# A change to a kernel

A Trainium2 kernel in Tile for eight cores. Each change is traced through the code before it is run; then its result is given, and at the end why.

## The inputs

From the reference program:

~~~python
D_MODEL = 1024
BATCH = 1
SEQ = 512
DEPTH = 2
GRID_W = 64
CTX_LEN = 256
EPS = 1e-6
CONV_DIM = 512
CONV_WIDTH = 31
MLSTM_HEADS = 4
MLSTM_QK = 64
MLSTM_V = 128
MLSTM_CHUNK = 64
AB_SIZES = (CONV_DIM, CONV_DIM, MLSTM_HEADS * MLSTM_QK, MLSTM_HEADS * MLSTM_QK,
            MLSTM_HEADS * MLSTM_V, MLSTM_HEADS * MLSTM_V, 4 * MLSTM_HEADS)
AB_IN = sum(AB_SIZES)
AB_OUT = CONV_DIM + MLSTM_HEADS * MLSTM_V
MLA_HEADS = 16
MLA_Q_LORA = 512
MLA_KV_LORA = 256
MLA_NOPE = 64
MLA_ROPE = 32
MLA_V = 64
MLA_QK = MLA_NOPE + MLA_ROPE
MLA_IN = MLA_Q_LORA + MLA_KV_LORA + MLA_ROPE
ROPE_BASE = 10000.0
ATTN_BLOCK = 128
FFN_DIM = 2816
FFN_CONV_WIDTH = 3
kernel_name = 'hybrid_conformer_mlstm_mla_prefix_dit'
~~~

The reference program's inputs, by name, type and shape, before any split over the cores:

~~~text
x: bfloat16 [1, 512, 1024]
c: bfloat16 [1, 1024]
ctx: bfloat16 [1, 256, 1024]
c_ctx: bfloat16 [1024]
ada_w: bfloat16 [2, 1024, 6144]
ada_b: bfloat16 [2, 6144]
ab_w_in: bfloat16 [1, 1024, 2576]
ab_gate_bias: bfloat16 [1, 16]
ab_conv_w: bfloat16 [1, 31, 512]
ab_conv_b: bfloat16 [1, 512]
ab_ln_g: bfloat16 [1, 512]
ab_ln_b: bfloat16 [1, 512]
ab_head_gain: bfloat16 [1, 512]
ab_w_out: bfloat16 [1, 1024, 1024]
mla_w_in: bfloat16 [1, 1024, 800]
mla_q_norm: bfloat16 [1, 512]
mla_kv_norm: bfloat16 [1, 256]
mla_w_uq: bfloat16 [1, 512, 1536]
mla_w_ukv: bfloat16 [1, 256, 2048]
mla_q_gain: bfloat16 [1, 96]
mla_k_gain: bfloat16 [1, 96]
mla_w_out: bfloat16 [1, 1024, 1024]
ffn_w_in: bfloat16 [2, 1024, 5632]
ffn_conv_w: bfloat16 [2, 3, 2816]
ffn_conv_b: bfloat16 [2, 2816]
ffn_w_out: bfloat16 [2, 2816, 1024]
~~~

## The kernel

This version passes the check below. Parts that the changes do not touch are left out, as marked.

~~~python
from contextlib import ExitStack
import numpy as np
import ml_dtypes
import concourse.bass as bass
from concourse import mybir
from concourse.kernels.custom_comms import mesh
BF = mybir.dt.bfloat16
F32 = mybir.dt.float32
F16 = mybir.dt.float16
ACT = mybir.ActivationFunctionType
ALU = mybir.AluOpType
AX = mybir.AxisListType
GROUPS = [list(range(8))]
EPS = 1e-6
NEG = -1.0e30
MESH = ("core_a", "core_b", "hbm")
def input_shard_spec():
    return {
        "ffn_w_out": (None, MESH, None),
        "ffn_conv_w": (None, None, MESH),
        "ffn_conv_b": (None, MESH),
        "mla_w_uq": (None, None, MESH),
        "mla_w_ukv": (None, None, MESH),
        "ab_conv_w": (None, None, MESH),
        "ab_conv_b": (None, MESH),
    }
def _tables():
# ... lines 28 to 53 left out
    ], axis=2).astype(np.float32)
# ... lines 55 to 62 left out
    C = np.repeat(c.T, 2, axis=0).astype(np.float32)
    S = np.repeat(s.T, 2, axis=0).astype(np.float32)
# ... lines 65 to 74 left out
    R = np.zeros((96, 96), np.float32)
# ... lines 76 to 84 left out
def kernel(tc, ins, outs):
# ... lines 86 to 90 left out
    def nosync(later, earlier, why):
        tc.add_manual_dep(later.ins, earlier.ins.name, mybir.DependencyInfo(
            mybir.DependencyClass.NoSync, mybir.DependencyReason.DATA), reason=why)
    with tc.sbuf_pool(name="w", bufs=1) as wp, tc.sbuf_pool(name="wk", bufs=1) as wk, \
            tc.sbuf_pool(name="rot", bufs=2) as rot, ExitStack() as scope, tc.psum_pool(name="ps", bufs=4) as pp:
        def ps2(name="pp"):
            return pp.tile([128, 2, 512], F32, name=name, tag="pp")
# ... lines 98 to 100 left out
        def gate(dmas, after):
            tc.add_manual_dep(dmas.ins, after.ins.name, mybir.DependencyInfo(
                mybir.DependencyClass.Sync, mybir.DependencyReason.DATA), reason="load order")
        def collective(out, in_, stream=None, **kind):
            reducing = "reduce" in kind
            with tc.collective(replica_groups=GROUPS, shared_outs=[out], shared_ins=[in_] if reducing else [], sems=1, stream=stream) as cc:
                (recv,) = cc.sems
                inc = cc.remote_dma_broadcast_einops(out, in_, remote_sem=recv, **kind)
                trig = cc.last_trigger
                cc.wait_inc(recv, inc, acquire=[out], acquire_for_writing=[in_] if reducing else [])
            return trig
        chain = {"on": False, "last": None}
        def _strict(fn):
            def run(*a, **k):
                i = fn(*a, **k)
                if chain["on"]:
                    if chain["last"] is not None:
                        nosync(i, chain["last"], "tensor engine order")
                    chain["last"] = i
                return i
            return run
        matmul, transpose = _strict(nc.tensor.matmul), _strict(nc.tensor.transpose)
        xo = s1.tile([96, 1024], BF, name="xo")
        ld(out=xo[32:96, :], in_=ins["x"][0][bass.ds(pid * 64, 64), :])
        ld(out=xo[0:32, :], in_=ins["ctx"][0][bass.ds(pid * 32, 32), :])
        crow = wp.tile([16, 128], BF, name="crow")
        lda(out=crow[0:8, :], in_=ins["c"][0].rearrange("(k p) -> k p", p=128))
        lda(out=crow[8:16, :], in_=ins["c_ctx"][:].rearrange("(k p) -> k p", p=128))
        identb = wp.tile([128, 128], BF, name="identb")
        lda(out=identb[:], in_=tab["identb"][:, :])
        identh = wp.tile([128, 128], F16, name="identh")
        nc.vector.tensor_copy(identh[:], identb[:])
        ada01 = wp.tile([128, 8, 2, 128], BF, name="ada01")
        for ch in range(2):
            ld(out=ada01[:, :, ch, :], in_=ins["ada_w"][0].rearrange("(k p) n -> p k n", p=128)[:, :, bass.ds(pid * 128 + 1024 * ch, 128)])
        adab01 = wp.tile([1, 2, 128], BF, name="adab01")
        ld(out=adab01[:], in_=ins["ada_b"][0:1, :].rearrange("o (c n) -> o c n", n=1024)[:, 0:2, bass.ds(pid * 128, 128)])
        xc = s1.tile([96, 8, 128], BF, name="xc")
        ld(out=xc[32:96], in_=ins["x"][0].rearrange("(r t) n -> t r n", t=64)[:, :, bass.ds(pid * 128, 128)])
        ld(out=xc[0:32], in_=ins["ctx"][0].rearrange("(r t) n -> t r n", t=32)[:, :, bass.ds(pid * 128, 128)])
        wab = wp.tile([128, 8, 450], BF, name="wab")
        abw = ins["ab_w_in"][0].rearrange("(k p) n -> p k n", p=128)
        for dst, src, n in ((448, dirn * 8 + head + 2560, 1), (449, dirn * 8 + head + 2564, 1), (320, head * 128 + 1536, 128),
                            (192, head * 64 + 1024, 64), (256, head * 64 + 1280, 64)):
            ld(out=wab[:, :, dst:dst + n], in_=abw[:, :, bass.ds(src, n)])
        gbias = wp.tile([128, 2], BF, name="gbias")
        for i in range(2):
            ld(out=gbias[:, i:i + 1], in_=ins["ab_gate_bias"][0:1, bass.ds(dirn * 8 + head + 4 * i, 1)].to_broadcast([128, 1]))
        dirt = wp.tile([128, 328], F32, name="dirt")
        ld(out=dirt[:], in_=tab["dirtab"][bass.ds(dirn, 1), :, :].rearrange("o p n -> (o p) n"))
        identf = wp.tile([128, 128], F32, name="identf")
        ld(out=identf[:], in_=tab["identf"][:, :])
        cwrow = s1.tile([31, 2, 64], BF, name="cwrow")
# ... lines 154 to 156 left out
        W = {}
        def load_ffn(L):
            wi = wp.tile([128, 8, 2, 352], BF, name=f"fwi{L}", tag="fwi")
            wo = wp.tile([128, 3, 1024], BF, name=f"fwo{L}", tag="t8" if L else "fwo0")
            fwi.append(wi)
            fwo.append(wo)
            ds = []
            for g in range(2):
                ds.append(ld(out=wi[:, :, g, :], in_=ins["ffn_w_in"][L].rearrange("(k p) n -> p k n", p=128)[:, :, bass.ds(pid * 352 + 2816 * g, 352)]))
            ds.append(ld(out=wo[:, 0:2, :], in_=ins["ffn_w_out"][L][0:256, :].rearrange("(k p) n -> p k n", p=128)))
            ds.append(ld(out=wo[0:96, 2, :], in_=ins["ffn_w_out"][L][256:352, :]))
            return ds
        def load_g1(after):
# ... lines 170 to 172 left out
            big = wp.tile([128, 4, 512], BF, name="big")
            ds.append(ld(out=big[:].rearrange("p a b -> p (a b)"), in_=tab["bigmask"][bass.ds(dirn, 1), :, :].rearrange("o p n -> (o p) n")))
            ada0 = wp.tile([128, 8, 512], BF, name="ada0", tag="t8")
            ds.append(ld(out=ada0[:], in_=ins["ada_w"][0].rearrange("(k p) n -> p k n", p=128)[:, :, bass.ds(pid * 512 + 2048, 512)]))
            ada1 = wp.tile([128, 8, 768], BF, name="ada1", tag="t12")
            ds.append(ld(out=ada1[:], in_=ins["ada_w"][1].rearrange("(k p) n -> p k n", p=128)[:, :, bass.ds(pid * 768, 768)]))
            adab = wp.tile([1, 1280], BF, name="adab")
            ds.append(ld(out=adab[:, 0:512], in_=ins["ada_b"][0:1, bass.ds(pid * 512 + 2048, 512)]))
            ds.append(ld(out=adab[:, 512:1280], in_=ins["ada_b"][1:2, bass.ds(pid * 768, 768)]))
            abwo = wp.tile([128, 8, 1024], BF, name="abwo", tag="wo")
# ... lines 183 to 187 left out
        def load_g2(after):
            ds = []
            mwi = wp.tile([128, 8, 800], BF, name="mwi", tag="t12")
            ds.append(ld(out=mwi[:], in_=ins["mla_w_in"][0].rearrange("(k p) n -> p k n", p=128)))
            wqn = wp.tile([128, 4, 128], BF, name="wqn")
            wqr = wp.tile([128, 4, 96], BF, name="wqr")
            nc.gpsimd.memset(wqr[:], 0.0)
            wkn = wp.tile([128, 2, 128], BF, name="wkn")
            wv = wp.tile([128, 2, 128], BF, name="wv")
# ... lines 197 to 204 left out
            ropeq = wp.tile([96, 2, 512], F16, name="ropeq")
            ds.append(ld(out=ropeq[:], in_=tab["ropeq"][:, :, :]))
            ropek = wp.tile([96, 2, 96], F32, name="ropek")
            ds.append(ld(out=ropek[64:96, :, :], in_=tab["ropek"][bass.ds(pid, 1), :, :, :].rearrange("o p a b -> (o p) a b")))
            rT = wp.tile([96, 96], BF, name="rT")
            ds.append(ld(out=rT[:], in_=tab["rT"][:, :]))
            rT2 = wp.tile([96, 96], BF, name="rT2")
# ... lines 212 to 215 left out
        def load_g3(after):
            ds = []
            mwo = wp.tile([128, 8, 1024], BF, name="mwo", tag="wo")
            ds.append(ld(out=mwo[:], in_=ins["mla_w_out"][0].rearrange("(k p) n -> p k n", p=128)))
            for d in ds:
                gate(d, after)
            W.update(mwo=mwo)
        def load_g4(after):
            for d in load_ffn(1):
                gate(d, after)
        onesb = wp.tile([128, 128], BF, name="onesb")
        nc.vector.memset(onesb[:], 1.0)
        ones16 = wp.tile([64, 128], BF, name="ones16")
        nc.vector.memset(ones16[:], 16.0)
        half1 = wp.tile([128, 128], BF, name="half1")
# ... lines 231 to 233 left out
        onesf = wp.tile([128, 128], F32, name="onesf")
        nc.vector.memset(onesf[:], 1.0)
        epst = wp.tile([128, 1], F32, name="epst")
        nc.vector.memset(epst[:], EPS)
        lnsc = wp.tile([128, 1], F32, name="lnsc")
# ... lines 239 to 241 left out
        V = nc.vector
        def rstd(out, ssum, n, rows=128, bias=0.0):
            act(out, ssum, ACT.Ln, scale=1.0 / n, bias=epst[0:rows, :])
            return act(out, out, ACT.Exp, scale=-0.5, bias=bias)
        warmb = wp.tile([128, 512], BF, name="warmb")
        nc.gpsimd.memset(warmb[:], 0.0)
        def warm(n, rhs=None, w=512):
            p = ps2("warm")
            for i in range(n):
                matmul(p[:, i % 2, 0:w], lhsT=onesb[:], rhs=warmb[:] if rhs is None else rhs, start=True, stop=True)
        junk = s1.tile([96, 1024], BF, name="junk")
        rso_ = s1.tile([96, 1], F32, name="rs_own")
        act(junk[:], xo[:], ACT.Square, accum_out=rso_[:])
        rstd(rso_[:], rso_[:], 1024, rows=96)
        rsa = s1.tile([96, 8], F32, name="rsa")
        collective(rsa[:].rearrange("p (r o) -> p r o", o=1), rso_[:], repeat="R p f -> S p R f", stream="mods")
        cs = s1.tile([16, 128], F32, name="cs")
# ... lines 259 to 261 left out
        csb = s1.tile([16, 128], F16, name="csb")
        V.tensor_tensor(csb[:], cs[:], crow[:], op=ALU.mult)
        pt = pp.tile([128, 1024], F16, name="ptc", tag="pp")
        transpose(pt[:, 0:16], csb[:], identh[0:16, 0:16])
        scT = wp.tile([128, 2, 8], F16, name="scT")
# ... lines 267 to 272 left out
        mod0 = wp.tile([128, 2, 2], F32, name="mod0")
        V.tensor_copy(mod0[:, 0, :], pm[:, 0, 0:2])
        V.tensor_scalar(mod0[:, 1, :], pm[:, 0, 2:4], 1.0, None, op0=ALU.add)
        xn = s1.tile([96, 8, 128], F16, name="xn")
# ... lines 277 to 281 left out
        vrow = s1.tile([64, 128], BF, name="vrow")
# ... lines 283 to 294 left out
        VB = 21
        for L in range(2):
# ... lines 297 to 301 left out
        ptx = pp.tile([128, 8, 96], F16, name="ptx", tag="pp")
        for r in range(8):
            transpose(ptx[:, r, :], xn[:, r, :], identh[0:96, 0:96])
        h0 = s1.tile([128, 768], F16, name="h0")
        V.tensor_scalar(h0[:, 0:256].rearrange("p (r t) -> p r t", t=32), ptx[:, :, 0:32], mod0[:, 1, 1:2], mod0[:, 0, 1:2], op0=ALU.mult, op1=ALU.add)
        last_h = V.tensor_scalar(h0[:, 256:768].rearrange("p (r t) -> p r t", t=64), ptx[:, :, 32:96], mod0[:, 1, 0:1], mod0[:, 0, 0:1], op0=ALU.mult, op1=ALU.add)
        hT0 = wk.tile([128, 8, 768], F16, name="hT0", tag="A0")
# ... lines 309 to 312 left out
        def mod(L, c, s, w, f0=0, nf=8):
            return mods[:, L, 8 * c + f0:8 * c + f0 + nf, s].unsqueeze(2).to_broadcast([128, nf, w])
        chain["on"] = True
        def proj_lat(p, c0, n):
            for k in range(8):
                matmul(p[0:n, 0, :], lhsT=wab[:, k, c0:c0 + n], rhs=hT0[:, k, 256:768], start=k == 0, stop=k == 7)
        def proj_ctx(p, c0, n):
            for k in range(8):
                matmul(p[0:n, 1, 0:256], lhsT=wab[:, k, c0:c0 + n], rhs=hT0[:, k, 0:256], start=k == 0, stop=k == 7)
        def proj(c0, n):
            p = ps2()
            proj_lat(p, c0, n)
            proj_ctx(p, c0, n)
            return p
        warm(10)
        vt1 = s1.tile([128, 6, 129], F16, name="vt1")
        V.memset(vt1[:, :, 128:129], 1.0)
        gt = s1.tile([128, 6, 2], F32, name="gt")
        gb = s1.tile([128, 2], F32, name="gb")
# ... lines 332 to 342 left out
        ptw = pp.tile([128, 1024], BF, name="ptw", tag="pp")
        transpose(ptw[:, 0:31], cwrow[:].rearrange("k s c -> k (s c)"), identb[0:31, 0:31])
        wT = s1.tile([128, 16, 2], F32, name="wT")
# ... lines 346 to 350 left out
        cw = s1.tile([128, 16, 2, 64], BF, name="cw")
        dm = s1.tile([128, 64], BF, name="dm")
# ... lines 353 to 357 left out
        pto = pp.tile([128, 8, 96], BF, name="pto", tag="pp")
        for f in range(8):
            transpose(pto[:, f, :], xo[:, 128 * f:128 * f + 128], identb[0:96, 0:96])
        xT = wp.tile([128, 8, 96], F32, name="xT")
        V.tensor_copy(xT[:], pto[:])
        lf = s1.tile([128, 6], F32, name="lf")
        tmp6 = s1.tile([128, 6], F32, name="tmp6")
# ... lines 365 to 368 left out
        x36 = s1.tile([128, 6, 6], F32, name="x36")
        X6 = s1.tile([128, 6], F32, name="X6")
        V.tensor_tensor(x36[:], lf[:].unsqueeze(1).to_broadcast([128, 6, 6]), p01.rearrange("p (a b) -> p a b", a=6), op=ALU.mult)
        V.tensor_reduce(X6[:], x36[:], axis=AX.X, op=ALU.add)
        qT = s1.tile([64, 768], F16, name="qT")
        kT = s1.tile([64, 768], F16, name="kT")
# ... lines 375 to 381 left out
        Bc = s1.tile([128, 6], F32, name="Bc")
        V.tensor_copy(Bc[:], pB[:, 0, 0:6])
        aj = s1.tile([128, 6], F32, name="aj")
        V.tensor_tensor(aj[:], gt[:, :, 0], Bc[:], op=ALU.subtract)
        def bcast_rows(col):
            p = ps2()
            for b in range(6):
                o = p[:, 0, 128 * (b - 2):128 * (b - 1)] if b >= 2 else p[:, 1, 128 * b:128 * b + 128]
                transpose(o, col[:, b:b + 1].to_broadcast([128, 128]), identf[:])
            return p
# ... lines 392 to 395 left out
        am = s1.tile([128, 128], F32, name="am")
        bm = s1.tile([128, 6], F32, name="bm")
        Mi = s1.tile([128, 6], F32, name="Mi")
# ... lines 399 to 406 left out
        nM = s1.tile([128, 6], F32, name="nM")
        V.tensor_scalar(nM[:], Mi[:], -1.0, None, op0=ALU.mult)
        P = s1.tile([128, 8, 2, 96], F16, name="P")
        sg = s1.tile([64, 768], F16, name="sg")
# ... lines 411 to 415 left out
        ld6 = nc.scalar.preload_act_table_set("natural_log_exp_and_others")
        nosync(ld6, last_sig, "table order")
        ul = s1.tile([128, 544], F16, name="ul")
        uc = s1.tile([128, 288], F16, name="uc")
        nc.gpsimd.memset(ul[:], 0.0)
        nc.gpsimd.memset(uc[:], 0.0)
        ptv = pp.tile([128, 1024], BF, name="ptv", tag="pp")
        transpose(ptv[:, 0:64], vrow[:], identb[0:64, 0:64])
        vt = wp.tile([128, 64], F32, name="vt")
        V.tensor_copy(vt[:], ptv[:, 0:64])
        pM = bcast_rows(nM)
        E = wk.tile([128, 6, 768], F16, name="E", tag="C")
        PT = E
        Ms = s1.tile([128, 768], F32, name="Ms")
        V.tensor_copy(Ms[:, 0:512], pM[:, 0, :])
        V.tensor_copy(Ms[:, 512:768], pM[:, 1, 0:256])
        def masked(eng, jb, c0, n, mb):
            t = rot.tile([128, 512], F32, name="ar" if eng is V else "arp")
            eng.tensor_tensor(t[:, 0:n], Ms[:, c0:c0 + n], big[:, mb, 0:n], op=ALU.add)
            act(E[:, jb, c0:c0 + n], t[:, 0:n], ACT.Exp, bias=aj[:, jb:jb + 1])
        for jb in range(2):
            act(E[:, jb, 0:512], Ms[:, 0:512], ACT.Exp, bias=aj[:, jb:jb + 1])
        masked(V, 2, 0, 512, 0)
        masked(nc.gpsimd, 3, 0, 512, 1)
        masked(V, 4, 0, 512, 2)
        masked(V, 0, 512, 256, 0)
        masked(V, 1, 512, 256, 1)
        masked(nc.gpsimd, 5, 0, 512, 3)
        def scores(jbs, q0, n):
            p = ps2()
            for i, jb in enumerate(jbs):
                matmul(p[:, i, 0:n], lhsT=kT[:, 128 * jb:128 * jb + 128], rhs=qT[:, q0:q0 + n], start=True, stop=True)
            return p
        def decay(p, jbs, c0, n):
            for i, jb in enumerate(jbs):
                V.tensor_tensor(PT[:, jb, c0:c0 + n], p[:, i, 0:n], E[:, jb, c0:c0 + n], op=ALU.mult)
        s01 = scores((0, 1), 256, 512)
        s23 = scores((2, 3), 256, 512)
        em = s1.tile([128, 6], F32, name="em")
        V.tensor_tensor(em[:], Mi[:], Bc[:], op=ALU.add)
        act(em[:], em[:], ACT.Exp, scale=-1.0)
        pa2 = proj(128, 64)
        V.tensor_tensor(ul[0:64, 15:527], pa2[0:64, 0, :], sg[:, 256:768], op=ALU.mult)
        V.tensor_tensor(uc[0:64, 15:271], pa2[0:64, 1, 0:256], sg[:, 0:256], op=ALU.mult)
        nc.gpsimd.tensor_copy(ul[64:128, 14:526], ul[0:64, 15:527])
        nc.gpsimd.tensor_copy(uc[64:128, 14:270], uc[0:64, 15:271])
        decay(s01, (0, 1), 0, 512)
        s45 = scores((4, 5), 256, 512)
# ... lines 464 to 472 left out
        for pz in range(2):
            rr = slice(64 * pz, 64 * pz + 64)
            act(P[0:64, :, 1, 32 + pz:96:2], pc[rr, 0, 0:256].rearrange("p (r t) -> p r t", t=32), ACT.Identity, bias=vt[rr, 20:21])
            act(P[0:64, :, 1, pz:32:2], pc[rr, 1, 0:128].rearrange("p (r t) -> p r t", t=16), ACT.Identity, bias=vt[rr, 20:21])
        hd = s1.tile([128, 6, 128], F16, name="hd")
        den = s1.tile([128, 6], F32, name="den")
        for half in range(2):
            p = ps2()
            for jj in range(3):
                b = 3 * half + jj
                o = p[:, 0, 129 * jj:129 * jj + 129]
                nj = 2 if b < 2 else 6
                for jb in range(nj):
                    c0 = 512 + 128 * b if b < 2 else 128 * (b - 2)
                    matmul(o, lhsT=PT[:, jb, c0:c0 + 128], rhs=vt1[:, jb, :], start=jb == 0, stop=jb == nj - 1)
            v3 = p[:, 0, 0:387].rearrange("p (j n) -> p j n", n=129)
            dh = den[:, 3 * half:3 * half + 3]
            V.scalar_tensor_tensor(dh, v3[:, :, 128], -1.0, em[:, 3 * half:3 * half + 3], op0=ALU.mult, op1=ALU.max)
            V.tensor_tensor(dh, v3[:, :, 128], dh, op=ALU.max)
            V.reciprocal(dh, dh)
            V.tensor_tensor(hd[:, 3 * half:3 * half + 3, :], v3[:, :, 0:128], dh.unsqueeze(2).to_broadcast([128, 3, 128]), op=ALU.mult)
        pth = pp.tile([128, 768], F16, name="pth", tag="pp")
        for b in range(6):
            last_t = transpose(pth[:, 128 * b:128 * b + 128], hd[:, b, :], identh[:])
        V.tensor_copy(P[:, :, 0, 0:32], pth[:, 0:256].rearrange("p (r t) -> p r t", t=32))
        V.tensor_copy(P[:, :, 0, 32:96], pth[:, 256:768].rearrange("p (r t) -> p r t", t=64))
        Q = s1.tile([128, 8, 2, 96], F16, name="Q")
        collective(Q[:].rearrange("p r a t -> p r (a t)"), P[:].rearrange("p r a t -> p r (a t)"), rearrange="R p S f -> S p R f")
        pm2 = ps2()
        modm = s1.tile([128, 10, 2], F32, name="modm")
        for m in range(10):
            w = ada0 if m < 4 else ada1
            c0 = 128 * m if m < 4 else 128 * (m - 4)
            for k in range(8):
                mm = matmul(pm2[:, 0, 2 * m:2 * m + 2], lhsT=w[:, k, c0:c0 + 128], rhs=scT[:, :, k], start=k == 0, stop=False)
                if m == 0 and k == 0:
                    nosync(mm, last_t, "mods after heads")
            matmul(pm2[:, 0, 2 * m:2 * m + 2], lhsT=adab[:, 128 * m:128 * m + 128], rhs=onesb[0:1, 0:2], start=False, stop=True)
        V.tensor_copy(modm[:].rearrange("p a b -> p (a b)"), pm2[:, 0, 0:20])
        modr = s1.tile([128, 8, 10, 2], F32, name="modr")
        collective(modr[:].rearrange("p r a b -> p r (a b)"), modm[:].rearrange("p a b -> p (a b)"), repeat="R p f -> S p R f", stream="mods")
        mods = wp.tile([128, 2, 48, 2], F32, name="mods")
        V.tensor_copy(mods[:, 0, 16:48, :].rearrange("p (r m) s -> p r m s", m=4), modr[:, :, 0:4, :])
        V.tensor_copy(mods[:, 1, :, :].rearrange("p (r m) s -> p r m s", m=6), modr[:, :, 4:10, :])
        for L, c in ((0, 4), (1, 1), (1, 4)):
            V.tensor_scalar(mods[:, L, 8 * c:8 * c + 8, :], mods[:, L, 8 * c:8 * c + 8, :], 1.0, None, op0=ALU.add)
        uT = s1.tile([128, 4, 96], F16, name="uT")
        so = s1.tile([128, 4, 96], F16, name="so")
        V.tensor_copy(uT[0:64], Q[0:64, 0:8:2, 1, :])
        V.tensor_copy(uT[64:128], Q[0:64, 1:8:2, 1, :])
        nc.gpsimd.tensor_copy(so[0:64], Q[64:128, 0:8:2, 1, :])
        nc.gpsimd.tensor_copy(so[64:128], Q[64:128, 1:8:2, 1, :])
        usq = s1.tile([128, 4, 96], BF, name="usq")
        act(usq[:], uT[:], ACT.Square)
        hs = s1.tile([128, 4, 96], F32, name="hs", tag="kT")
        V.tensor_tensor(hs[:], Q[:, 0:8:2, 0, :], Q[:, 1:8:2, 0, :], op=ALU.add)
        hsq = s1.tile([128, 4, 96], BF, name="hsq")
        act(hsq[:], hs[:], ACT.Square)
# ... lines 531 to 535 left out
        ph = ps2()
        matmul(ph[:, 0, 0:384], lhsT=onesb[:], rhs=hsq[:].rearrange("p a b -> p (a b)"), start=True, stop=True)
        warm(8)
        mu = s1.tile([128, 96], F32, name="mu")
        var = s1.tile([128, 96], F32, name="var")
        V.tensor_scalar(mu[:], pl[:, 0, 0:96], 1.0 / 512, None, op0=ALU.mult)
        V.tensor_tensor(var[:], mu[:], mu[:], op=ALU.mult)
        V.scalar_tensor_tensor(var[:], pl[:, 1, 0:96], 1.0 / 512, var[:], op0=ALU.mult, op1=ALU.subtract)
        V.tensor_scalar(var[:], var[:], 0.0, None, op0=ALU.max)
        un = s1.tile([128, 4, 96], F32, name="un", tag="sg")
        V.tensor_tensor(un[:], uT[:], mu[:].unsqueeze(1).to_broadcast([128, 4, 96]), op=ALU.subtract)
        hr = s1.tile([128, 4, 96], F32, name="hr", tag="qT")
        rstd(hr[:].rearrange("p a b -> p (a b)"), ph[:, 0, 0:384], 128)
        silu_set = nc.scalar.preload_act_table_set("silu_and_others")
        nosync(silu_set, rstd(var[:], var[:], 1), "table order")
        mix = s1.tile([128, 8, 96], F16, name="mix", tag="xn")
        V.tensor_tensor(un[:], un[:], var[:].unsqueeze(1).to_broadcast([128, 4, 96]), op=ALU.mult)
        for m in range(4):
            last_si = act(mix[:, m, :], un[:, m, :], ACT.Silu, scale=vt[:, m:m + 1], bias=vt[:, 4 + m:5 + m])
            if m == 0:
                nosync(last_si, silu_set, "table order")
        nosync(nc.scalar.preload_act_table_set("natural_log_exp_and_others"), last_si, "table order")
        V.tensor_tensor(hs[:], hs[:], hr[:], op=ALU.mult)
        for m in range(4):
            V.scalar_tensor_tensor(mix[:, 4 + m, :], hs[:, m, :], vt[:, 8 + m:9 + m], so[:, m, :], op0=ALU.mult, op1=ALU.mult)
        def out_proj(w, rhs_list, WT):
            p = (ps2(), ps2())
            for f in range(8):
                o = p[f // 4][:, f // 4, (f % 4) * WT:(f % 4) * WT + WT]
                for k, r in enumerate(rhs_list):
                    matmul(o, lhsT=w[:, k, 128 * f:128 * f + 128], rhs=r, start=k == 0, stop=k == len(rhs_list) - 1)
            return p
        def segs(WT):
            return ((1, 0, 32), (0, 32, 64)) if WT == 96 else ((0, 0, 64),)
        def resid_psum(xin, p, L, c, WT):
            t = wk.tile([128, 8, 96], F32, name="rtmp", tag="rtmp")
            for bank in range(2):
                y = p[bank][:, bank, 0:4 * WT].rearrange("p (f t) -> p f t", t=WT)
                fs = slice(4 * bank, 4 * bank + 4)
                for s, o, w in segs(WT):
                    V.tensor_tensor(t[:, fs, o:o + w], y[:, :, o:o + w], mod(L, c, s, w, 4 * bank, 4), op=ALU.mult)
                V.tensor_tensor(xin[:, fs], xin[:, fs], t[:, fs, 0:WT], op=ALU.add)
        def resid_sb(xin, r, L, c, WT, f0, nf):
            t = wk.tile([128, 2, 96], F32, name="rtq", tag="rtq")
            for s, o, w in segs(WT):
                V.tensor_tensor(t[:, 0:nf, o:o + w], r[:, :, o:o + w], mod(L, c, s, w, f0, nf), op=ALU.mult)
            V.tensor_tensor(xin, xin, t[:, 0:nf, 0:WT], op=ALU.add)
        def modnorm(xin, L, c, WT, out, step=4):
            sq = wk.tile([128, 8, 96], BF, name="sq", tag="sq")
            t = wk.tile([128, 8, 96], F32, name="rtmp", tag="rtmp")
            p = ps2()
            for f0 in range(0, 8, step):
                fs = slice(f0, f0 + step)
                act(sq[:, fs, 0:WT], xin[:, fs], ACT.Square)
                for s, o, w in segs(WT):
                    V.tensor_tensor(t[:, fs, o:o + w], xin[:, fs, o:o + w], mod(L, c + 1, s, w, f0, step), op=ALU.mult)
                for f in range(f0, f0 + step):
                    matmul(p[:, 0, 0:WT], lhsT=onesb[:], rhs=sq[:, f, 0:WT], start=f == 0, stop=f == 7)
            rr = wk.tile([128, 96], F32, name="rr", tag="rr")
            rstd(rr[:, 0:WT], p[:, 0, 0:WT], 1024)
            for f0, nf, eng in ((0, 1, nc.gpsimd), (1, 3, V), (4, 2, nc.gpsimd), (6, 2, V)):
                fs = slice(f0, f0 + nf)
                eng.tensor_tensor(t[:, fs, 0:WT], t[:, fs, 0:WT], rr[:, 0:WT].unsqueeze(1).to_broadcast([128, nf, WT]), op=ALU.mult)
                for s, o, w in segs(WT):
                    eng.tensor_tensor(out[:, fs, o:o + w], t[:, fs, o:o + w], mod(L, c, s, w, f0, nf), op=ALU.add)
        y = out_proj(abwo, [mix[:, k, :] for k in range(8)], 96)
        chain["on"] = False
        resid_psum(xT[:], y, 0, 2, 96)
        def ffn(L, xin, WT, after_half=None):
            hm = wk.tile([128, 8, 96], F16, name=f"hm{L}")
            modnorm(xin, L, 3, WT, hm)
            hT = []
            for hf in range(2):
                h = wk.tile([128, 8, 4, WT], F16, name=f"hT{L + 1}{hf}", tag=f"A{hf}")
                hh = hm[:, 4 * hf:4 * hf + 4, 0:WT]
                trigF = collective(h[:].rearrange("p r f t -> p r (f t)"), hh.rearrange("p f t -> p (f t)") if WT == 96 else hh,
                                   repeat="R p f -> S p R f" if WT == 96 else "R p f t -> S p R (f t)", stream=f"ag{hf}")
                hT.append(h)
            if L == 0:
                load_g2(trigF)
                load_g3(trigF)
            chain["on"] = True
            warm(8, hm[:].rearrange("p f t -> p (f t)")[:, 0:512] if WT == 96 else hm[:, :, 0:64])
            o0 = VB + 12 * L
            actT = wk.tile([128, 3, 768], F16, name="actT", tag="actT")
# ... lines 621 to 623 left out
            for ntok, a0, w, o in (lat, ctx) if WT == 96 else (lat,):
                for mt in range(3):
                    n = msz[mt]
                    cg = [vt[0:n, o0 + (2 * i + mt if mt < 2 else 6 + i):o0 + (2 * i + mt if mt < 2 else 6 + i) + 1] for i in range(3)]
                    cb = vt[0:n, o0 + 9 + mt:o0 + 10 + mt]
                    p = ps2()
                    for hf in range(2):
# ... lines 631 to 633 left out
                    t = rot.tile([128, 512], F32, name="cv")
                    g = p[0:n, 0, 0:ntok]
                    act(t[0:n, 0:ntok], g, ACT.Identity, scale=cg[1], bias=cb)
                    V.scalar_tensor_tensor(t[0:n, 1:ntok], g[:, 0:ntok - 1], cg[0], t[0:n, 1:ntok], op0=ALU.mult, op1=ALU.add)
                    V.scalar_tensor_tensor(t[0:n, 0:ntok - 1], g[:, 1:ntok], cg[2], t[0:n, 0:ntok - 1], op0=ALU.mult, op1=ALU.add)
                    ge = rot.tile([128, 512], F16, name="ge")
                    last = act(ge[0:n, 0:ntok], t[0:n, 0:ntok], ACT.Gelu_apprx_tanh)
                    V.tensor_tensor(actT[0:n, mt, a0:a0 + ntok], p[0:n, 1, 0:ntok], ge[0:n, 0:ntok], op=ALU.mult)
            pre = nc.scalar.preload_act_table_set("natural_log_exp_and_others")
            nosync(pre, last, "table order")
            def down(o, f, mt, a0, ntok):
                n = msz[mt]
                matmul(o, lhsT=fwo[L][0:n, mt, 128 * f:128 * f + 128], rhs=actT[0:n, mt, a0:a0 + ntok], start=mt == 0, stop=mt == 2)
            RSI = [wk.tile([128, 8, 2, WT], F16, name=f"rsi{L}{q}", tag=f"B{q}") for q in range(4)]
            RSO = [wk.tile([128, 2, WT], F16, name=f"rso{L}{q}") for q in range(4)]
            def evac(q, p, w, o, engs):
                for i in range(2):
                    dst, src = RSI[q][:, :, i, o:o + w], p[i].rearrange("p (r t) -> p r t", t=w)
                    if engs[i]:
                        nc.scalar.copy(dst, src)
                    else:
                        V.tensor_copy(dst, src)
            def scatter(q):
                collective(RSO[q][:], RSI[q][:], reduce="R p S f t -> S p f t", op=ALU.add, stream=f"rs{q % 2}")
            def lat_mm(p, q, mts):
                for mt in mts:
                    for i in range(2):
                        down(p[:, i, :], 2 * q + i, mt, 0, 512)
            if WT == 96:
                pc = None
                def lat_q(q):
                    p = ps2()
                    lat_mm(p, q, range(3))
                    evac(q, (p[:, 0, :], p[:, 1, :]), 64, 32, (1, 1))
                def ctx_q(q):
                    for i in range(2):
                        for mt in range(3):
                            down(pc[:, q % 2, 256 * i:256 * i + 256], 2 * q + i, mt, 512, 256)
                    evac(q, (pc[:, q % 2, 0:256], pc[:, q % 2, 256:512]), 32, 0, (0, 0))
                    scatter(q)
# ... lines 674 to 682 left out
                ctx_q(3)
            else:
                tiles = [ps2() for q in range(3)]
                for q in range(3):
                    lat_mm(tiles[q], q, range(2))
                for q in range(4):
                    if q == 3:
                        tiles.append(ps2())
                    lat_mm(tiles[q], q, (2,) if q < 3 else range(3))
                    evac(q, (tiles[q][:, 0, :], tiles[q][:, 1, :]), 64, 0, (1, 0))
                    scatter(q)
            chain["on"] = False
            for q in range(4):
                resid_sb(xin[:, 2 * q:2 * q + 2, :], RSO[q], L, 5, WT, 2 * q, 2)
                if after_half is not None and q % 2:
                    after_half(q // 2)
        ffn(0, xT[:], 96)
        mwi, wqn, wqr, wkn, wv, ropeq, ropek, rT = (W[k] for k in ("mwi", "wqn", "wqr", "wkn", "wv", "ropeq", "ropek", "rT"))
        rT2 = W["rT2"]
        scope.close()
        s2 = scope.enter_context(tc.sbuf_pool(name="s2", bufs=1, reuse_waits="tile"))
        rot2 = scope.enter_context(tc.sbuf_pool(name="rot2", bufs=2, reuse_waits="tile"))
        h1 = s2.tile([128, 8, 96], F16, name="h1")
        modnorm(xT[:], 1, 0, 96, h1)
        M6k = s2.tile([128, 288], F16, name="M6k")
        nc.gpsimd.memset(M6k[:], 0.0)
        M6q = s2.tile([128, 256], F16, name="M6q")
        chain["on"] = True
        pk, pr = ps2(), ps2()
        for m in range(2):
# ... lines 713 to 716 left out
        sqk = s2.tile([128, 192], BF, name="sqk")
        act(sqk[:], pk[:, 0, 0:192], ACT.Square)
        gk = s2.tile([96, 96], F16, name="gk")
        act(gk[:], pr[0:96, 0, 0:96], ACT.Copy, scale=vt[0:96, 19:20])
        act(M6k[32:64, 192:288], pr[64:96, 0, 0:96], ACT.Square, scale=0.25)
        pq = ps2()
        def queries_in(m):
            for k in range(8):
                matmul(pq[:, 0, 64 * m:64 * m + 64], lhsT=mwi[:, k, 128 * m:128 * m + 128], rhs=h1[:, k, 32:96], start=k == 0, stop=k == 7)
        queries_in(0)
        pn = ps2()
        for m in range(2):
            matmul(pn[:, 0, 0:96], lhsT=onesb[:], rhs=sqk[:, 96 * m:96 * m + 96], start=m == 0, stop=m == 1)
        matmul(pn[0:96, 1, 0:96], lhsT=rT[:], rhs=gk[:], start=True, stop=True)
        rk = s2.tile([128, 96], F32, name="rk")
        rstd(rk[:], pn[:, 0, 0:96], 256)
        for m in range(1, 4):
            queries_in(m)
        kt1 = s2.tile([96, 2, 96], F32, name="kt1")
        V.tensor_tensor(kt1[64:96, 1, :], gk[64:96, :], ropek[64:96, 0, :], op=ALU.mult)
        for m in range(2):
            V.scalar_tensor_tensor(M6k[:, 96 * m:96 * m + 96], pk[:, 0, 96 * m:96 * m + 96], vt[:, 16 + m:17 + m], rk[:], op0=ALU.mult, op1=ALU.mult)
        V.tensor_tensor(kt1[64:96, 0, :], pn[64:96, 1, 0:96], ropek[64:96, 1, :], op=ALU.mult)
        V.tensor_tensor(M6k[64:96, 192:288], kt1[64:96, 0, :], kt1[64:96, 1, :], op=ALU.add)
        V.tensor_tensor(M6k[0:32, 192:288], kt1[64:96, 0, :], kt1[64:96, 1, :], op=ALU.add)
        MK = wk.tile([128, 8, 288], F16, name="MK", tag="C")
        collective(MK[:], M6k[:], repeat="R p f -> S p R f", stream="ag0")
        sqq = s2.tile([128, 256], BF, name="sqq")
        act(sqq[:], pq[:, 0, 0:256], ACT.Square)
# ... lines 746 to 748 left out
        rq = s2.tile([128, 64], F32, name="rq")
        rstd(rq[:], pn2[:, 0, 0:64], 512)
        for m in range(4):
            V.scalar_tensor_tensor(M6q[:, 64 * m:64 * m + 64], pq[:, 0, 64 * m:64 * m + 64], vt[:, 12 + m:13 + m], rq[:], op0=ALU.mult, op1=ALU.mult)
        MQ = wk.tile([128, 8, 256], F16, name="MQ", tag="CQ")
        trigM = collective(MQ[:], M6q[:], repeat="R p f -> S p R f", stream="ag1")
        load_g4(trigM)
        warm(20, M6k[:, 0:256], 256)
        pkn = ps2()
        for hf in range(2):
            for m in range(2):
                matmul(pkn[:, hf, 0:384], lhsT=wkn[:, m, :], rhs=MK[:, 4 * hf:4 * hf + 4, 96 * m:96 * m + 96], start=m == 0, stop=m == 1)
        ks = s2.tile([128, 2, 384], BF, name="ks")
        act(ks[:], pkn[:, :, 0:384], ACT.Square)
        ckc = s2.tile([128, 2, 8, 96], F16, name="ckc")
        V.tensor_copy(ckc[:, 0], MK[:, :, 0:96])
        nc.gpsimd.tensor_copy(ckc[:, 1], MK[:, :, 96:192])
        vv = s2.tile([128, 2, 6, 128], F16, name="vv")
        nc.gpsimd.memset(vv[:], 1.0)
        pv_ = ps2()
        for b in range(6):
            for m in range(2):
                matmul(pv_[:, b // 3, 128 * (b % 3):128 * (b % 3) + 128], lhsT=ckc[:, m].rearrange("p r t -> p (r t)")[:, 128 * b:128 * b + 128],
                       rhs=wv[:, m, :], start=m == 0, stop=m == 1)
        psk = ps2()
        for hf in range(2):
            matmul(psk[:, hf, 0:384], lhsT=half1[:], rhs=ks[:, hf, :], start=True, stop=False)
            matmul(psk[:, hf, 0:384], lhsT=ones16[32:64, :], rhs=MK[32:64, 4 * hf:4 * hf + 4, 192:288], start=False, stop=True)
        rrk = s2.tile([128, 2, 384], F32, name="rrk")
        rstd(rrk[:], psk[:, :, 0:384], 96)
        pqn, pqr = ps2(), ps2()
        for k in range(4):
            matmul(pqn[:, 0, :], lhsT=wqn[:, k, :], rhs=MQ[:, :, 64 * k:64 * k + 64], start=k == 0, stop=k == 3)
        for k in range(4):
            matmul(pqr[0:96, 0, :], lhsT=wqr[:, k, :], rhs=MQ[:, :, 64 * k:64 * k + 64], start=k == 0, stop=k == 3)
        qsN = s2.tile([128, 512], BF, name="qsN")
        qsR = s2.tile([96, 512], BF, name="qsR")
        gq = s2.tile([96, 512], F16, name="gq")
        act(qsN[:], pqn[:, 0, :], ACT.Square)
        act(qsR[:], pqr[0:96, 0, :], ACT.Square)
        act(gq[:], pqr[0:96, 0, :], ACT.Copy, scale=vt[0:96, 45:46])
        psq = ps2()
        matmul(psq[:, 0, :], lhsT=half1[:], rhs=qsN[:], start=True, stop=False)
        matmul(psq[:, 0, :], lhsT=half1[0:96, :], rhs=qsR[:], start=False, stop=True)
        matmul(psq[0:96, 1, :], lhsT=rT2[:], rhs=gq[:], start=True, stop=True)
        rrq = s2.tile([128, 512], F32, name="rrq")
        rstd(rrq[:], psq[:, 0, :], 96, bias=lnsc[:])
        v5 = pv_[:, :, 0:384].rearrange("p a (b h n) -> p a b h n", b=3, h=2)
        for a in range(2):
            nc.scalar.copy(vv[:, 0, 3 * a:3 * a + 3, 0:64], v5[:, a, :, 0, :])
            nc.scalar.copy(vv[:, 1, 3 * a:3 * a + 3, 64:128], v5[:, a, :, 1, :])
        t1 = s2.tile([96, 512], F32, name="t1")
        t2 = s2.tile([96, 512], F32, name="t2")
        nc.gpsimd.tensor_tensor(t2[:], gq[:], ropeq[:, 0, :], op=ALU.mult)
        qa = [s2.tile([97, 512], F16, name=f"qa{h}") for h in range(2)]
        ka = [s2.tile([97, 768], F16, name=f"ka{h}") for h in range(2)]
        for h in range(2):
            nc.gpsimd.memset(ka[h][96:97], 64.0)
            hs_ = slice(64 * h, 64 * h + 64)
            hr_ = slice(64 * h, 64 * h + 32)
            V.scalar_tensor_tensor(ka[h][0:64, :].rearrange("p (a b) -> p a b", a=2), pkn[hs_, :, 0:384], vt[hs_, 47:48], rrk[hs_], op0=ALU.mult, op1=ALU.mult)
            eng = V if h == 0 else nc.gpsimd
            eng.tensor_tensor(ka[h][64:96, :].rearrange("p (r t) -> p r t", t=96), MK[hr_, :, 192:288], rrk[hr_].rearrange("p a (r t) -> p (a r) t", t=96), op=ALU.mult)
        V.tensor_tensor(t1[:], psq[0:96, 1, :], ropeq[:, 1, :], op=ALU.mult)
        V.tensor_tensor(t1[:], t1[:], t2[:], op=ALU.add)
        for h in range(2):
            hs_ = slice(64 * h, 64 * h + 64)
            hr_ = slice(64 * h, 64 * h + 32)
            V.tensor_tensor(qa[h][64:96, :], t1[hr_], rrq[hr_], op=ALU.mult)
            V.scalar_tensor_tensor(qa[h][0:64, :], pqn[hs_, 0, :], vt[hs_, 46:47], rrq[hs_], op0=ALU.mult, op1=ALU.mult)
        nm = s2.tile([128, 2, 4], F32, name="nm")
        nmb = s2.tile([128, 2, 4], F16, name="nmb")
        def maxima(h):
            for qt in range(4):
                p = ps2()
                for hf in range(2):
                    matmul(p[:, hf, 0:384], lhsT=qa[h][0:96, 128 * qt:128 * qt + 128], rhs=ka[h][0:96, 384 * hf:384 * hf + 384], start=True, stop=True)
                V.tensor_reduce(nm[:, h, qt:qt + 1], p[:, :, 0:384], axis=AX.XY, op=ALU.max, negate=True)
            V.tensor_scalar(nmb[:, h, :], nm[:, h, :], 1.0 / 64, None, op0=ALU.mult)
        def max_row(h):
            p = ps2()
            for qt in range(4):
                matmul(p[0:1, 0, 128 * qt:128 * qt + 128], lhsT=nmb[:, h, qt:qt + 1], rhs=identh[:], start=True, stop=True)
            nc.scalar.copy(qa[h][96:97, :], p[0:1, 0, :])
        at = s2.tile([128, 512], F16, name="at")
        po = [None, None]
        def pv(h, pe, j):
            for i in range(2):
                kb = 2 * j + i
                matmul(po[h][:, 0, :], lhsT=vv[:, h, kb, :], rhs=pe[:, i, :], start=kb == 0, stop=kb == 5)
        def attend(h, between):
            prev = None
            for j in range(3):
                p = ps2()
                for i in range(2):
                    matmul(p[:, i, :], lhsT=ka[h][:, 128 * (2 * j + i):128 * (2 * j + i) + 128], rhs=qa[h][:], start=True, stop=True)
                pe = rot2.tile([128, 2, 512], F16, name="pe")
                act(pe[:], p[:], ACT.Exp)
                if j == 0:
                    between()
                    po[h] = ps2()
                if prev is not None:
                    pv(h, prev, j - 1)
                prev = pe
            pv(h, prev, 2)
        def finish_head(h):
            dn, vr = (slice(64, 128), slice(0, 64)) if h == 0 else (slice(0, 64), slice(64, 128))
            rd = rot2.tile([128, 512], F32, name="rd")
            act(rd[vr, :], po[h][dn, 0, :], ACT.Ln)
            act(rd[vr, :], rd[vr, :], ACT.Exp, scale=-1.0)
            V.tensor_tensor(at[vr, :], po[h][vr, 0, :], rd[vr, :], op=ALU.mult)
        maxima(0)
        max_row(0)
        attend(0, lambda: maxima(1))
        max_row(1)
        attend(1, lambda: finish_head(0))
        finish_head(1)
        chain["on"] = False
        ar8 = s2.tile([128, 8, 64], F16, name="ar8")
        mesh.tile_mesh_alltoall_device(tc, ar8[:], at[:].rearrange("p (s t) -> p s t", t=64), replica_groups=GROUPS)
        y = out_proj(W["mwo"], [ar8[:, k, :] for k in range(8)], 64)
        xl = wp.tile([128, 8, 64], F32, name="xl")
        nc.gpsimd.tensor_copy(xl[:], xT[:, :, 32:96])
        resid_psum(xl[:], y, 1, 2, 64)
        ov = outs[0][0].rearrange("(r t) n -> t r n", t=64)
        def store_half(hf):
            xb = s2.tile([128, 4, 64], BF, name=f"xb{hf}")
            V.tensor_copy(xb[:], xl[:, 4 * hf:4 * hf + 4, :])
            pf = pp.tile([128, 4, 128], BF, name="pf", tag="pp")
            for f in range(4):
                transpose(pf[0:64, f, :], xb[:, f, :], identb[:])
            fo = s2.tile([64, 512], BF, name=f"fo{hf}")
            V.tensor_copy(fo[:].rearrange("p (f n) -> p f n", f=4), pf[0:64, :, :])
            FA = wk.tile([64, 8, 512], BF, name=f"FA{hf}", tag="C" if hf else "CQ")
            collective(FA[:], fo[:], repeat="R p f -> S p R f", stream=f"ag{hf}")
            nc.sync.dma_start(out=ov[:, :, 512 * hf:512 * hf + 512], in_=FA[:])
        ffn(1, xl[:], 64, store_half)
~~~

## The check

Each version is built for the chip and then run in the instruction-level simulator with its race detector on. The run must end, and the outputs must be finite and agree with the reference within bounds. A version can fail by a data race, a semaphore race, a deadlock, NaN or inf, wrong values, a read of memory that it has not written, or a refusal by the build. The simulator fills memory that was never written with NaN and refuses most reads of bytes that still belong to an earlier tile. Tile gives a tile its slot at its first write; tiles of one tag take their slots in the order in which the code first writes them, while other ready work may be reordered; a deadlock over slots is found when the kernel is built.

## Change 1, to the kernel above

~~~diff
--- before.py
+++ after.py
@@ -645,16 +645,18 @@
                 n = msz[mt]
                 matmul(o, lhsT=fwo[L][0:n, mt, 128 * f:128 * f + 128], rhs=actT[0:n, mt, a0:a0 + ntok], start=mt == 0, stop=mt == 2)
             RSI = [wk.tile([128, 8, 2, WT], F16, name=f"rsi{L}{q}", tag=f"B{q}") for q in range(4)]
-            RSO = [wk.tile([128, 2, WT], F16, name=f"rso{L}{q}") for q in range(4)]
+            pair = [wk.tile([128, 2, 8, 2, WT], F16, name=f"rso{L}{i}", tag=f"A{i}") for i in range(2)]
+            RSO = [pair[q // 2][:, q % 2] for q in range(4)]
             def evac(q, p, w, o, engs):
                 for i in range(2):
                     dst, src = RSI[q][:, :, i, o:o + w], p[i].rearrange("p (r t) -> p r t", t=w)
                     if engs[i]:
-                        nc.scalar.copy(dst, src)
+                        nosync(nc.scalar.copy(dst, src), pre, "activations first")
                     else:
                         V.tensor_copy(dst, src)
             def scatter(q):
-                collective(RSO[q][:], RSI[q][:], reduce="R p S f t -> S p f t", op=ALU.add, stream=f"rs{q % 2}")
+                collective(RSO[q].rearrange("p r f t -> p r (f t)"), RSI[q][:].rearrange("p r f t -> p r (f t)"),
+                           rearrange="R p S f -> S p R f", stream=f"rs{q % 2}")
             def lat_mm(p, q, mts):
                 for mt in mts:
                     for i in range(2):
@@ -691,9 +693,15 @@
                     lat_mm(tiles[q], q, (2,) if q < 3 else range(3))
                     evac(q, (tiles[q][:, 0, :], tiles[q][:, 1, :]), 64, 0, (1, 0))
                     scatter(q)
+            ys = []
+            for q in range(4):
+                p = ps2()
+                for r in range(8):
+                    matmul(p[:, 0, 0:2 * WT], lhsT=identh[:], rhs=RSO[q][:, r].rearrange("p f t -> p (f t)"), start=r == 0, stop=r == 7)
+                ys.append(p[:, 0, 0:2 * WT].rearrange("p (f t) -> p f t", t=WT))
             chain["on"] = False
             for q in range(4):
-                resid_sb(xin[:, 2 * q:2 * q + 2, :], RSO[q], L, 5, WT, 2 * q, 2)
+                resid_sb(xin[:, 2 * q:2 * q + 2, :], ys[q], L, 5, WT, 2 * q, 2)
                 if after_half is not None and q % 2:
                     after_half(q // 2)
         ffn(0, xT[:], 96)
@@ -701,7 +709,7 @@
         rT2 = W["rT2"]
         scope.close()
         s2 = scope.enter_context(tc.sbuf_pool(name="s2", bufs=1, reuse_waits="tile"))
-        rot2 = scope.enter_context(tc.sbuf_pool(name="rot2", bufs=2, reuse_waits="tile"))
+        rot2 = scope.enter_context(tc.sbuf_pool(name="rot2", bufs=3, reuse_waits="tile"))
         h1 = s2.tile([128, 8, 96], F16, name="h1")
         modnorm(xT[:], 1, 0, 96, h1)
         M6k = s2.tile([128, 288], F16, name="M6k")
@@ -770,12 +778,27 @@
             for m in range(2):
                 matmul(pv_[:, b // 3, 128 * (b % 3):128 * (b % 3) + 128], lhsT=ckc[:, m].rearrange("p r t -> p (r t)")[:, 128 * b:128 * b + 128],
                        rhs=wv[:, m, :], start=m == 0, stop=m == 1)
+        v5 = pv_[:, :, 0:384].rearrange("p a (b h n) -> p a b h n", b=3, h=2)
+        for a in range(2):
+            V.tensor_copy(vv[:, 0, 3 * a:3 * a + 3, 0:64], v5[:, a, :, 0, :])
+            V.tensor_copy(vv[:, 1, 3 * a:3 * a + 3, 64:128], v5[:, a, :, 1, :])
         psk = ps2()
         for hf in range(2):
             matmul(psk[:, hf, 0:384], lhsT=half1[:], rhs=ks[:, hf, :], start=True, stop=False)
             matmul(psk[:, hf, 0:384], lhsT=ones16[32:64, :], rhs=MK[32:64, 4 * hf:4 * hf + 4, 192:288], start=False, stop=True)
         rrk = s2.tile([128, 2, 384], F32, name="rrk")
         rstd(rrk[:], psk[:, :, 0:384], 96)
+        qa = [s2.tile([97, 512], F16, name=f"qa{h}") for h in range(2)]
+        ka = [s2.tile([97, 768], F16, name=f"ka{h}") for h in range(2)]
+        for h in range(2):
+            nc.gpsimd.memset(ka[h][96:97], 64.0)
+        def krope(h):
+            hr_ = slice(64 * h, 64 * h + 32)
+            nc.gpsimd.tensor_tensor(ka[h][64:96, :].rearrange("p (r t) -> p r t", t=96), MK[hr_, :, 192:288], rrk[hr_].rearrange("p a (r t) -> p (a r) t", t=96), op=ALU.mult)
+        def keys(h):
+            hs_ = slice(64 * h, 64 * h + 64)
+            V.scalar_tensor_tensor(ka[h][0:64, :].rearrange("p (a b) -> p a b", a=2), pkn[hs_, :, 0:384], vt[hs_, 47:48], rrk[hs_], op0=ALU.mult, op1=ALU.mult)
+        krope(0)
         pqn, pqr = ps2(), ps2()
         for k in range(4):
             matmul(pqn[:, 0, :], lhsT=wqn[:, k, :], rhs=MQ[:, :, 64 * k:64 * k + 64], start=k == 0, stop=k == 3)
@@ -785,46 +808,40 @@
         qsR = s2.tile([96, 512], BF, name="qsR")
         gq = s2.tile([96, 512], F16, name="gq")
         act(qsN[:], pqn[:, 0, :], ACT.Square)
+        for h in range(1):
+            keys(h)
+        V.tensor_scalar(gq[:], pqr[0:96, 0, :], vt[0:96, 45:46], None, op0=ALU.mult)
         act(qsR[:], pqr[0:96, 0, :], ACT.Square)
-        act(gq[:], pqr[0:96, 0, :], ACT.Copy, scale=vt[0:96, 45:46])
         psq = ps2()
         matmul(psq[:, 0, :], lhsT=half1[:], rhs=qsN[:], start=True, stop=False)
         matmul(psq[:, 0, :], lhsT=half1[0:96, :], rhs=qsR[:], start=False, stop=True)
         matmul(psq[0:96, 1, :], lhsT=rT2[:], rhs=gq[:], start=True, stop=True)
         rrq = s2.tile([128, 512], F32, name="rrq")
         rstd(rrq[:], psq[:, 0, :], 96, bias=lnsc[:])
-        v5 = pv_[:, :, 0:384].rearrange("p a (b h n) -> p a b h n", b=3, h=2)
-        for a in range(2):
-            nc.scalar.copy(vv[:, 0, 3 * a:3 * a + 3, 0:64], v5[:, a, :, 0, :])
-            nc.scalar.copy(vv[:, 1, 3 * a:3 * a + 3, 64:128], v5[:, a, :, 1, :])
         t1 = s2.tile([96, 512], F32, name="t1")
         t2 = s2.tile([96, 512], F32, name="t2")
         nc.gpsimd.tensor_tensor(t2[:], gq[:], ropeq[:, 0, :], op=ALU.mult)
-        qa = [s2.tile([97, 512], F16, name=f"qa{h}") for h in range(2)]
-        ka = [s2.tile([97, 768], F16, name=f"ka{h}") for h in range(2)]
-        for h in range(2):
-            nc.gpsimd.memset(ka[h][96:97], 64.0)
+        def queries_nope(h):
             hs_ = slice(64 * h, 64 * h + 64)
-            hr_ = slice(64 * h, 64 * h + 32)
-            V.scalar_tensor_tensor(ka[h][0:64, :].rearrange("p (a b) -> p a b", a=2), pkn[hs_, :, 0:384], vt[hs_, 47:48], rrk[hs_], op0=ALU.mult, op1=ALU.mult)
-            eng = V if h == 0 else nc.gpsimd
-            eng.tensor_tensor(ka[h][64:96, :].rearrange("p (r t) -> p r t", t=96), MK[hr_, :, 192:288], rrk[hr_].rearrange("p a (r t) -> p (a r) t", t=96), op=ALU.mult)
-        V.tensor_tensor(t1[:], psq[0:96, 1, :], ropeq[:, 1, :], op=ALU.mult)
-        V.tensor_tensor(t1[:], t1[:], t2[:], op=ALU.add)
-        for h in range(2):
-            hs_ = slice(64 * h, 64 * h + 64)
+            V.scalar_tensor_tensor(qa[h][0:64, :], pqn[hs_, 0, :], vt[hs_, 46:47], rrq[hs_], op0=ALU.mult, op1=ALU.mult)
+        def queries_rope(h):
             hr_ = slice(64 * h, 64 * h + 32)
             V.tensor_tensor(qa[h][64:96, :], t1[hr_], rrq[hr_], op=ALU.mult)
-            V.scalar_tensor_tensor(qa[h][0:64, :], pqn[hs_, 0, :], vt[hs_, 46:47], rrq[hs_], op0=ALU.mult, op1=ALU.mult)
+        V.tensor_tensor(t1[:], psq[0:96, 1, :], ropeq[:, 1, :], op=ALU.mult)
+        queries_nope(0)
+        V.tensor_tensor(t1[:], t1[:], t2[:], op=ALU.add)
+        queries_rope(0)
+        krope(1)
         nm = s2.tile([128, 2, 4], F32, name="nm")
         nmb = s2.tile([128, 2, 4], F16, name="nmb")
-        def maxima(h):
-            for qt in range(4):
+        def maxima(h, qts):
+            for qt in qts:
                 p = ps2()
                 for hf in range(2):
                     matmul(p[:, hf, 0:384], lhsT=qa[h][0:96, 128 * qt:128 * qt + 128], rhs=ka[h][0:96, 384 * hf:384 * hf + 384], start=True, stop=True)
-                V.tensor_reduce(nm[:, h, qt:qt + 1], p[:, :, 0:384], axis=AX.XY, op=ALU.max, negate=True)
-            V.tensor_scalar(nmb[:, h, :], nm[:, h, :], 1.0 / 64, None, op0=ALU.mult)
+                V.tensor_reduce(nm[:, h, qt:qt + 1], p[:, :, 0:384], axis=AX.XY, op=ALU.max)
+        def max_scale(h):
+            V.tensor_scalar(nmb[:, h, :], nm[:, h, :], -1.0 / 64, None, op0=ALU.mult)
         def max_row(h):
             p = ps2()
             for qt in range(4):
@@ -836,32 +853,45 @@
             for i in range(2):
                 kb = 2 * j + i
                 matmul(po[h][:, 0, :], lhsT=vv[:, h, kb, :], rhs=pe[:, i, :], start=kb == 0, stop=kb == 5)
-        def attend(h, between):
-            prev = None
-            for j in range(3):
-                p = ps2()
-                for i in range(2):
-                    matmul(p[:, i, :], lhsT=ka[h][:, 128 * (2 * j + i):128 * (2 * j + i) + 128], rhs=qa[h][:], start=True, stop=True)
-                pe = rot2.tile([128, 2, 512], F16, name="pe")
-                act(pe[:], p[:], ACT.Exp)
-                if j == 0:
-                    between()
-                    po[h] = ps2()
-                if prev is not None:
-                    pv(h, prev, j - 1)
-                prev = pe
-            pv(h, prev, 2)
+        def score(h, j):
+            p = ps2()
+            for i in range(2):
+                matmul(p[:, i, :], lhsT=ka[h][:, 128 * (2 * j + i):128 * (2 * j + i) + 128], rhs=qa[h][:], start=True, stop=True)
+            pe = rot2.tile([128, 2, 512], F16, name="pe")
+            act(pe[:], p[:], ACT.Exp)
+            return pe
         def finish_head(h):
             dn, vr = (slice(64, 128), slice(0, 64)) if h == 0 else (slice(0, 64), slice(64, 128))
-            rd = rot2.tile([128, 512], F32, name="rd")
+            rd = rot.tile([128, 512], F32, name="rd", tag="ar")
             act(rd[vr, :], po[h][dn, 0, :], ACT.Ln)
             act(rd[vr, :], rd[vr, :], ACT.Exp, scale=-1.0)
             V.tensor_tensor(at[vr, :], po[h][vr, 0, :], rd[vr, :], op=ALU.mult)
-        maxima(0)
+        maxima(0, range(4))
+        max_scale(0)
         max_row(0)
-        attend(0, lambda: maxima(1))
+        keys(1)
+        queries_nope(1)
+        queries_rope(1)
+        e0 = score(0, 0)
+        e1 = score(0, 1)
+        po[0] = ps2()
+        pv(0, e0, 0)
+        e2 = score(0, 2)
+        maxima(1, (0,))
+        pv(0, e1, 1)
+        maxima(1, (1,))
+        pv(0, e2, 2)
+        maxima(1, (2, 3))
+        max_scale(1)
         max_row(1)
-        attend(1, lambda: finish_head(0))
+        e0 = score(1, 0)
+        e1 = score(1, 1)
+        po[1] = ps2()
+        pv(1, e0, 0)
+        e2 = score(1, 2)
+        finish_head(0)
+        pv(1, e1, 1)
+        pv(1, e2, 2)
         finish_head(1)
         chain["on"] = False
         ar8 = s2.tile([128, 8, 64], F16, name="ar8")
~~~

### Trace

1. The diff, hunk by hunk.
 - `ffn`: `RSO` becomes halves of two `wk` tiles under tags `A0`/`A1`. The ACT copies in `evac` gain an edge on `pre`. `scatter` changes from a reducing collective to `rearrange="R p S f -> S p R f"`.
 - `ffn` tail: four PSUM tiles `ys` (tag `pp`), each summing eight rank slices with `identh`; `resid_sb` reads them.
 - `rot2` goes from 2 to 3 bufs.
 - The `vv` copies move to V, ahead of `psk`. `qa`/`ka` and their row-96 memset move earlier, and `krope`/`keys` appear.
 - `gq` moves from ACT to V. Query work is split per head.
 - `maxima` drops `negate`, and `max_scale` uses -1/64.
 - `attend` is unrolled, and `rd` moves to `rot` tag `ar`.

2. Size of `pair`. For WT=96 it is 2*8*2*96*2 = 6144 bytes per partition. `h` under the same tag is 8*4*96*2 = 6144, and `hT0` under `A0` is 8*768*2 = 12288. No slot grows. The eight old `rso` tiles (4*384 + 4*256 = 2560 bytes) are gone.

3. Is `A0` still holding gathered `h` when peers write `pair[0]`? The first write is `scatter(0)`. It follows the gate/up loop over `lat, ctx`, and the only consumers of `hT` belong there (partly left out). `pair` is declared in `shared_outs=[out]` and acquired, as `h` was on the same tag. First writes on `A0` run `hT0`, `h` L0, `pair` L0, `h` L1, `pair` L1. The L0 pair's readers are the `ys` matmuls, which precede the L1 gather. The order has no cycle.

4. Two collectives now fill one tile: q=0 on `rs0` writes `pair[0][:, 0]`, and q=1 on `rs1` writes `pair[0][:, 1]`. The byte ranges are 0..3071 and 3072..6143, hence disjoint. Each has its own `recv`, and each acquires its own half. The release of the older tile must precede both. The tile takes its slot as one whole, as with `M6k`, whose parts are written by GpSimd, ACT and V. The Trainium skill does not say how a partial shared output is treated; the printed lines show no unordered pair.

5. Collective shapes. Input `RSI[q]` becomes [128, 8, 192] as p, S, f; the output half becomes [128, 8, 192] as p, R, f. This is the form of the `Q` collective. Slice r of `RSO[q]` is then rank r's partial for this core's tokens, so the sum over r equals the old reduction. At L=1, f is 128.

6. Does L=1 overwrite `RSI` tag `B{q}` while the send still reads it, now that `acquire_for_writing` is gone? Without a reduction the input is read by this core's own DMA, an ordinary read that Tile tracks. `P` is sent the same way, and its bytes are reused when `s1` closes. Moreover, L=1's `evac` lies behind attention and further exchanges. Closed.

7. `ys` matmuls: `lhsT=identh` F16 [128,128], `rhs` [128, 192] F16, output 192 fp32 columns in bank 0 of its tile. Trip r=0 has start, r=3 accumulates, r=7 stops. Groups sit in separate two-bank tiles, so no `first_mm` clears another group's bits, which the Trainium skill's PSUM page says happens per bank and quadrant. `identh` was filled on V near the start.

8. Slots for `ys`: four slots of two banks. At L=1, `tiles[0..3]` hold all four; `ys[0]` takes the first one released by `evac`, which needs no later matmul. At L=0, `pc` ends with `ctx_q(3)` (the schedule between is left out). `ys` q=3 needs a fourth release, from earlier evacuations only. `pf` in `store_half(0)` is a fifth tile; `resid_sb` for q=0 and q=1 has already been issued and frees `ys[0]`. The `modnorm` after L0 behaves likewise. No cycle.

9. `resid_sb` on PSUM: one PSUM tensor `ys[q]` and one SBUF tensor `mods`, output SBUF, all on V. The limit of one PSUM tensor input is met.

10. Can the edge of `evac` on `pre` loop? `pre` depends on `last`, a gelu earlier in the code, and the copies come after both on ACT. No.

11. Moved reads. `krope(0)` reads `MK[0:32]` and `rrk[0:32]`; `rrk` is written by `rstd` just above. It is now on GpSimd with output partitions 64..95. Is a partition shift there legal? `nc.gpsimd.tensor_copy(ul[64:128, ...], ul[0:64, ...])` shifts by 64 in the passing code, and both operands are SBUF. `krope(1)` has 64..95 on both sides. `keys(0)` reads `pkn`, `vt`, `rrk`, all written. The row-96 memsets precede any score.

12. `vv` on V: the GpSimd memset to 1.0 comes earlier in code, the copies overlap it, and Tile orders them. `pv_` is complete after six blocks. Then `gq` on V and `qsR` on ACT both read `pqr`; Tile serialises same-bank accesses of two engines.

13. Slots through attention. `pkn` now lives until `keys(1)` and `pqn` until `queries_nope(1)`, both after `max_row(0)`. Before `psq`: `pkn`, `pv_`, `psk`, `pqn` are four. `pqr` takes `pv_`'s or `psk`'s slot, released by V copies or `rstd`; `psq` takes the other. Live then: `pkn`, `pqn`, `pqr`, `psq`. `maxima(0)` needs `pqr` or `psq` back, which `gq`/`qsR` and `rrq`/`t1` give without any later matmul. Its four tiles and `max_row(0)` then rotate through two slots. `keys(1)` and `queries_nope(1)` need only V, `rrk` and `rrq`. A deadlock would need a release behind a later PE instruction, and none is found.

14. Unrolled heads. Head 0: two score tiles, `po[0]`, and a third score tile fill four. `maxima(1, (0,))` takes a tile freed by an Exp. Head 1: `po[0]`, two scores and `po[1]` fill four; `score(1,2)` waits only for an Exp. `finish_head(0)` then frees `po[0]`. For `pe`, with three bufs, head 1's `e0` reuses the slot read by `pv(0, e0, 0)`, already issued. Each `pv` has kb 0..5 once per head, start at 0 and stop at 5.

15. Values: max times -1/64, against row 96 of 64.0, gives minus the max as before. `queries_rope(0)` follows the `t1` add. Head 1's `ka`, `qa` rows are all written before `maxima(1)`; `max_row(1)` writes row 96 before `score(1, 0)`.

16. Space: `rot2` held `pe` 2*2048 and `rd` 2*2048 = 8192 bytes and now holds 3*2048 = 6144. `rd` at [128,512] F32 matches the `ar` tile, long finished by then.

17. Weighing: every suspicion ended at a printed line. The riskiest access is the peers' write into half of a recycled `A0` tile; it is closed by `shared_outs=[out]` with `acquire=[out]`, after the last `hT` reads. The builder's treatment of that half is the remaining doubt, then slot pressure around `pkn` and `pqn`. The forecast is a pass.

Verdict before the run: it passes the check (chance of passing: 77 in 100).

### Result

The version passed the check.

## Why change 1 passed

A near version was refused by the build:

~~~text
ValueError: Not enough space for pool "rot2" with 16 kb per partition, max_allocated=0 in MemoryType.SB. There was 10.8125 kb per partition left
Pool allocated at kernel.py:792
~~~

From that version to this one:

~~~diff
--- before.py
+++ after.py
@@ -710,5 +710,5 @@
         scope.close()
         s2 = scope.enter_context(tc.sbuf_pool(name="s2", bufs=1, reuse_waits="tile"))
-        rot2 = scope.enter_context(tc.sbuf_pool(name="rot2", bufs=2, reuse_waits="tile"))
+        rot2 = scope.enter_context(tc.sbuf_pool(name="rot2", bufs=3, reuse_waits="tile"))
         h1 = s2.tile([128, 8, 96], F16, name="h1")
         modnorm(xT[:], 1, 0, 96, h1)
@@ -858,10 +858,10 @@
             for i in range(2):
                 matmul(p[:, i, :], lhsT=ka[h][:, 128 * (2 * j + i):128 * (2 * j + i) + 128], rhs=qa[h][:], start=True, stop=True)
-            pe = rot2.tile([128, 2, 512], F16, name="pe", tag=f"pe{j}")
+            pe = rot2.tile([128, 2, 512], F16, name="pe")
             act(pe[:], p[:], ACT.Exp)
             return pe
         def finish_head(h):
             dn, vr = (slice(64, 128), slice(0, 64)) if h == 0 else (slice(0, 64), slice(64, 128))
-            rd = rot2.tile([128, 512], F32, name="rd")
+            rd = rot.tile([128, 512], F32, name="rd", tag="ar")
             act(rd[vr, :], po[h][dn, 0, :], ACT.Ln)
             act(rd[vr, :], rd[vr, :], ACT.Exp, scale=-1.0)
~~~

The place that the near run shows to be tight is SBUF space for `rot2`. The near version gave each score its own tag, `tag=f"pe{j}"`, with `bufs=2`, and kept `rd` in the same pool. A `pe` tile is 2*512*2 = 2048 bytes per partition and `rd` is 512*4 = 2048. Three `pe` tags and one `rd` tag, two slots each, make 8*2048 = 16384 bytes: the "16 kb per partition" of the message, against 10.8125 kb left.

This version removes the tag, so all `pe` tiles share one tag with three slots, and `rd = rot.tile([128, 512], F32, name="rd", tag="ar")` borrows existing slots of the same size. `rot2` then asks for 3*2048 = 6144 bytes. If the same space is left, 11072 - 6144 = 4928 bytes remain. The rule, from the language's description, is that tiles of one tag share `bufs` slots; the limit is in the message.

Three slots are enough for the new order. Head 1's first `pe` is the fourth tile of the tag, and the slot's reader `pv(0, e0, 0)` is written well before it. The four `ar` uses in `masked(V, ...)` lie far earlier, and `rot` stays open past `scope.close()`.

The trace in hindsight. The forecast was right. The run contradicts no step, but steps 3 and 17 lean on `acquire=[out]` for a guard it does not give: it makes this core's later reads and writes of the buffer wait for the count, and cannot hold a peer's write back until the last `hT` reads. Of the two arguments named there, only `shared_outs=[out]` can bear on that order. Step 16 decided the point that the near run shows to be tight: `rot2` falls from 8192 to 6144 bytes, which recounts correctly. It compared only with the passing kernel and did not form the remaining space, which the message now gives. Step 14 has the matching order of `pe` slots. The result settles, for the build and the simulator, the doubt of step 17 about two collectives writing halves of one recycled `A0` tile, and the doubt about PSUM slots around `pkn` and `pqn`. Steps 3 and 8 rested partly on left-out lines of `ffn`; step 4's view of a partial shared output was an assumption. Behaviour on a chip: not run.

To carry over. When a change gives loop tiles tags of their own or moves a tile between pools, multiply tags by `bufs` by bytes for that pool, then check that the slots left still cover the order of writes and last reads.
